# NSA key/value compression MLP in the mixer: weights made stationary, the two compressions run as one staged generator

A Trainium2 kernel in Tile, reviewed for correctness before it was run.

## The reference

~~~python
import numpy as np
import jax
import jax.numpy as jnp
from jax import lax
D_MODEL = 1024
BATCH = 1
SEQ = 512
DEPTH = 2
HEAD_DIM = 64
N_MIX_HEADS = D_MODEL // HEAD_DIM
MIX_WIDTH = N_MIX_HEADS * HEAD_DIM
NSA_HEADS = N_MIX_HEADS // 2
FOX_HEADS = N_MIX_HEADS // 4
SB_HEADS = N_MIX_HEADS - NSA_HEADS - FOX_HEADS
NSA_KV_GROUPS = 2
NSA_HEADS_PER_GROUP = NSA_HEADS // NSA_KV_GROUPS
NSA_CMP_LEN = 32
NSA_CMP_STRIDE = 16
NSA_CMP_HIDDEN = 128
NSA_SLC_LEN = 64
NSA_TOP_N = 16
NSA_WINDOW = 512
NSA_N_BRANCHES = 3
NSA_Q_BLOCK = 32
Q_BLOCK = 128
ROPE_THETA = 10000.0
RMS_EPS = 1e-6
PLE_DIM = 256
D_FF = -(-(8 * D_MODEL) // (3 * 256)) * 256
NEG_INF = -1e30
FORCE = 1e9
TINY = 1e-20
_NSA_KV = NSA_KV_GROUPS * HEAD_DIM
IN_SPLITS = (
    NSA_HEADS * HEAD_DIM,
    _NSA_KV, _NSA_KV,
    _NSA_KV, _NSA_KV,
    _NSA_KV, _NSA_KV,
    NSA_HEADS * NSA_N_BRANCHES,
    FOX_HEADS * HEAD_DIM, FOX_HEADS * HEAD_DIM, FOX_HEADS * HEAD_DIM,
    FOX_HEADS,
    SB_HEADS * HEAD_DIM, SB_HEADS * HEAD_DIM, SB_HEADS * HEAD_DIM,
)
IN_WIDTH = sum(IN_SPLITS)
kernel_name = "hybrid_nsa_fox_stickbreaking_parallel_heads"
def rms_norm(x, g):
    xf = x.astype(jnp.float32)
    y = xf * lax.rsqrt(jnp.mean(xf * xf, axis=-1, keepdims=True) + RMS_EPS)
    return (y * g.astype(jnp.float32)).astype(x.dtype)
def rope(x, positions):
    half = x.shape[-1] // 2
    inv_freq = ROPE_THETA ** (-jnp.arange(half, dtype=jnp.float32) / half)
    ang = positions.astype(jnp.float32)[..., None] * inv_freq
    cos = jnp.cos(ang)[:, :, None, :]
    sin = jnp.sin(ang)[:, :, None, :]
    xf = x.astype(jnp.float32)
    x1, x2 = xf[..., :half], xf[..., half:]
    return jnp.concatenate([x1 * cos - x2 * sin, x2 * cos + x1 * sin], axis=-1).astype(x.dtype)
def masked_softmax(logits, mask):
    l = jnp.where(mask, logits, NEG_INF)
    m = jnp.max(l, axis=-1, keepdims=True)
    e = jnp.where(mask, jnp.exp(l - m), 0.0)
    return e / jnp.maximum(jnp.sum(e, axis=-1, keepdims=True), TINY)
def compress_blocks(kv, pos_emb, w1, w2):
    b, s, g, d = kv.shape
    n_cmp = (s - NSA_CMP_LEN) // NSA_CMP_STRIDE + 1
    idx = np.arange(n_cmp)[:, None] * NSA_CMP_STRIDE + np.arange(NSA_CMP_LEN)[None, :]
    blocks = kv[:, idx] + pos_emb[:, None, :]
    blocks = blocks.transpose(0, 1, 3, 2, 4).reshape(b, n_cmp, g, NSA_CMP_LEN * d)
    return jax.nn.gelu(blocks @ w1) @ w2
def nsa_attention(q, k_cmp, v_cmp, k_slc, v_slc, k_win, v_win, gates,
                  pos_k, w1_k, w2_k, pos_v, w1_v, w2_v):
    b, s, h, d = q.shape
    g_, hpg, tq, win = NSA_KV_GROUPS, NSA_HEADS_PER_GROUP, NSA_Q_BLOCK, NSA_WINDOW
    scale = d ** -0.5
    kc = compress_blocks(k_cmp, pos_k, w1_k, w2_k)
    vc = compress_blocks(v_cmp, pos_v, w1_v, w2_v)
    n_cmp = kc.shape[1]
    cmp_start = np.arange(n_cmp) * NSA_CMP_STRIDE
    cmp_end = jnp.asarray(cmp_start + NSA_CMP_LEN - 1)
    n_blk = s // NSA_SLC_LEN
    n_sel = min(NSA_TOP_N, n_blk)
    blk_start = np.arange(n_blk) * NSA_SLC_LEN
    overlap = jnp.asarray(((cmp_start[:, None] < blk_start[None, :] + NSA_SLC_LEN)
                           & (cmp_start[:, None] + NSA_CMP_LEN > blk_start[None, :])).astype(np.float32))
    ks_blocks = k_slc.reshape(b, n_blk, NSA_SLC_LEN, g_, d).transpose(0, 3, 1, 2, 4)
    vs_blocks = v_slc.reshape(b, n_blk, NSA_SLC_LEN, g_, d).transpose(0, 3, 1, 2, 4)
    pad = ((0, 0), (win, 0), (0, 0), (0, 0))
    kw_pad = jnp.pad(k_win, pad)
    vw_pad = jnp.pad(v_win, pad)
    b_idx = jnp.arange(b)[:, None, None, None]
    g_idx = jnp.arange(g_)[None, :, None, None]
    blk_ids = jnp.arange(n_blk)
    win_off = jnp.arange(win + tq)
    slc_off = jnp.arange(NSA_SLC_LEN)
    def step(args):
        q_blk, g_blk, q0 = args
        t = q0 + jnp.arange(tq)
        qg = q_blk.reshape(b, tq, g_, hpg, d)
        s_c = jnp.einsum('btghd,bngd->bghtn', qg, kc).astype(jnp.float32) * scale
        p_c = masked_softmax(s_c, cmp_end[None, :] <= t[:, None])
        o_c = jnp.einsum('bghtn,bngd->btghd', p_c.astype(vc.dtype), vc)
        imp = jnp.einsum('bghtn,nj->bgtj', p_c, overlap)
        cur = t // NSA_SLC_LEN
        valid = blk_ids[None, :] <= cur[:, None]
        forced = ((blk_ids[None, :] == 0) | (blk_ids[None, :] == cur[:, None])
                  | (blk_ids[None, :] == cur[:, None] - 1))
        score = jnp.where(forced, FORCE, jnp.where(valid, imp, -FORCE))
        _, sel = lax.top_k(score, n_sel)
        ks = ks_blocks[b_idx, g_idx, sel]
        vs = vs_blocks[b_idx, g_idx, sel]
        s_s = jnp.einsum('btghd,bgtnkd->bghtnk', qg, ks).astype(jnp.float32) * scale
        kpos = sel[..., None] * NSA_SLC_LEN + slc_off
        mask_s = (kpos <= t[:, None, None])[:, :, None].reshape(b, g_, 1, tq, n_sel * NSA_SLC_LEN)
        p_s = masked_softmax(s_s.reshape(b, g_, hpg, tq, n_sel * NSA_SLC_LEN), mask_s)
        p_s = p_s.reshape(b, g_, hpg, tq, n_sel, NSA_SLC_LEN)
        o_s = jnp.einsum('bghtnk,bgtnkd->btghd', p_s.astype(vs.dtype), vs)
        kw = lax.dynamic_slice_in_dim(kw_pad, q0, win + tq, axis=1)
        vw = lax.dynamic_slice_in_dim(vw_pad, q0, win + tq, axis=1)
        s_pos = q0 - win + win_off
        diff = t[:, None] - s_pos[None, :]
        mask_w = (diff >= 0) & (diff < win) & (s_pos[None, :] >= 0)
        s_w = jnp.einsum('btghd,bkgd->bghtk', qg, kw).astype(jnp.float32) * scale
        p_w = masked_softmax(s_w, mask_w)
        o_w = jnp.einsum('bghtk,bkgd->btghd', p_w.astype(vw.dtype), vw)
        gt = g_blk.reshape(b, tq, g_, hpg, NSA_N_BRANCHES)
        o = gt[..., 0:1] * o_c + gt[..., 1:2] * o_s + gt[..., 2:3] * o_w
        return o.reshape(b, tq, h, d)
    nqb = s // tq
    q_b = q.reshape(b, nqb, tq, h, d).swapaxes(0, 1)
    g_b = gates.reshape(b, nqb, tq, h, NSA_N_BRANCHES).swapaxes(0, 1)
    starts = jnp.arange(nqb, dtype=jnp.int32) * tq
    out = lax.map(step, (q_b, g_b, starts))
    return out.swapaxes(0, 1).reshape(b, s, h, d)
def forgetting_attention(q, k, v, log_f):
    b, s, h, d = q.shape
    scale = d ** -0.5
    c = jnp.cumsum(log_f.astype(jnp.float32), axis=1).transpose(0, 2, 1)
    s_idx = jnp.arange(s)
    def step(args):
        q_blk, c_blk, q0 = args
        t = q0 + jnp.arange(Q_BLOCK)
        logits = (jnp.einsum('bthd,bshd->bhts', q_blk, k).astype(jnp.float32) * scale
                  + c_blk[..., None] - c[:, :, None, :])
        p = masked_softmax(logits, s_idx[None, :] <= t[:, None])
        return jnp.einsum('bhts,bshd->bthd', p.astype(v.dtype), v)
    nqb = s // Q_BLOCK
    q_b = q.reshape(b, nqb, Q_BLOCK, h, d).swapaxes(0, 1)
    c_b = c.reshape(b, h, nqb, Q_BLOCK).transpose(2, 0, 1, 3)
    starts = jnp.arange(nqb, dtype=jnp.int32) * Q_BLOCK
    out = lax.map(step, (q_b, c_b, starts))
    return out.swapaxes(0, 1).reshape(b, s, h, d)
def stick_breaking_attention(q, k, v):
    b, s, h, d = q.shape
    scale = d ** -0.5
    s_idx = jnp.arange(s)
    def step(args):
        q_blk, q0 = args
        t = q0 + jnp.arange(Q_BLOCK)
        z = jnp.einsum('bthd,bshd->bhts', q_blk, k).astype(jnp.float32) * scale
        mask = s_idx[None, :] < t[:, None]
        log_rest = jnp.where(mask, jax.nn.log_sigmoid(-z), 0.0)
        after = lax.cumsum(log_rest, axis=3, reverse=True) - log_rest
        a = jnp.where(mask, jnp.exp(jax.nn.log_sigmoid(z) + after), 0.0)
        return jnp.einsum('bhts,bshd->bthd', a.astype(v.dtype), v)
    nqb = s // Q_BLOCK
    q_b = q.reshape(b, nqb, Q_BLOCK, h, d).swapaxes(0, 1)
    starts = jnp.arange(nqb, dtype=jnp.int32) * Q_BLOCK
    out = lax.map(step, (q_b, starts))
    return out.swapaxes(0, 1).reshape(b, s, h, d)
def setup_inputs(seed: int = 0) -> dict:
    key = jax.random.key(seed)
    ks = jax.random.split(key, 24)
    f32 = jnp.float32
    L = DEPTH
    def nrm(k, shape, scale):
        return jax.random.normal(k, shape, f32) * scale
    cmp_in = NSA_CMP_LEN * HEAD_DIM
    return {
        "x": nrm(ks[0], (BATCH, SEQ, D_MODEL), 1.0),
        "p": nrm(ks[1], (DEPTH, BATCH, SEQ, PLE_DIM), 1.0),
        "positions": jnp.tile(jnp.arange(SEQ, dtype=jnp.int32)[None, :], (BATCH, 1)),
        "norm_mix": 1.0 + nrm(ks[2], (L, D_MODEL), 0.02),
        "w_in": nrm(ks[3], (L, D_MODEL, IN_WIDTH), D_MODEL ** -0.5),
        "b_nsa_gate": nrm(ks[4], (L, NSA_HEADS * NSA_N_BRANCHES), 0.1),
        "b_forget": 2.0 + nrm(ks[5], (L, FOX_HEADS), 0.5),
        "nsa_cmp_pos_k": nrm(ks[6], (L, NSA_CMP_LEN, HEAD_DIM), 0.1),
        "nsa_cmp_w1_k": nrm(ks[7], (L, cmp_in, NSA_CMP_HIDDEN), cmp_in ** -0.5),
        "nsa_cmp_w2_k": nrm(ks[8], (L, NSA_CMP_HIDDEN, HEAD_DIM), NSA_CMP_HIDDEN ** -0.5),
        "nsa_cmp_pos_v": nrm(ks[9], (L, NSA_CMP_LEN, HEAD_DIM), 0.1),
        "nsa_cmp_w1_v": nrm(ks[10], (L, cmp_in, NSA_CMP_HIDDEN), cmp_in ** -0.5),
        "nsa_cmp_w2_v": nrm(ks[11], (L, NSA_CMP_HIDDEN, HEAD_DIM), NSA_CMP_HIDDEN ** -0.5),
        "head_norm": 1.0 + nrm(ks[12], (L, MIX_WIDTH), 0.02),
        "w_out": nrm(ks[13], (L, MIX_WIDTH, D_MODEL), MIX_WIDTH ** -0.5),
        "norm_ffn": 1.0 + nrm(ks[14], (L, D_MODEL), 0.02),
        "w_ffn_gate": nrm(ks[15], (L, D_MODEL, D_FF), D_MODEL ** -0.5),
        "w_ffn_up": nrm(ks[16], (L, D_MODEL, D_FF), D_MODEL ** -0.5),
        "w_ffn_down": nrm(ks[17], (L, D_FF, D_MODEL), D_FF ** -0.5),
        "norm_ple": 1.0 + nrm(ks[18], (L, D_MODEL), 0.02),
        "w_ple_proj": nrm(ks[19], (L, PLE_DIM, D_MODEL), PLE_DIM ** -0.5),
        "w_ple_gate": nrm(ks[20], (L, D_MODEL, D_MODEL), D_MODEL ** -0.5),
        "norm_final": 1.0 + nrm(ks[21], (D_MODEL,), 0.02),
    }
def reference(x, p, positions, norm_mix, w_in, b_nsa_gate, b_forget,
              nsa_cmp_pos_k, nsa_cmp_w1_k, nsa_cmp_w2_k,
              nsa_cmp_pos_v, nsa_cmp_w1_v, nsa_cmp_w2_v,
              head_norm, w_out, norm_ffn, w_ffn_gate, w_ffn_up, w_ffn_down,
              norm_ple, w_ple_proj, w_ple_gate, norm_final):
    b, s, _ = x.shape
    offsets = [int(o) for o in np.cumsum(IN_SPLITS)[:-1]]
    def heads(a, n):
        return a.reshape(b, s, n, HEAD_DIM)
    h = x
    for i in range(DEPTH):
        hn = rms_norm(h, norm_mix[i])
        proj = hn @ w_in[i]
        (nq, nkc, nvc, nks, nvs, nkw, nvw, ngate,
         fq, fk, fv, ff, sq, sk, sv) = jnp.split(proj, offsets, axis=-1)
        nq = rope(heads(nq, NSA_HEADS), positions)
        nkc = rope(heads(nkc, NSA_KV_GROUPS), positions)
        nks = rope(heads(nks, NSA_KV_GROUPS), positions)
        nkw = rope(heads(nkw, NSA_KV_GROUPS), positions)
        gates = jax.nn.sigmoid(ngate.reshape(b, s, NSA_HEADS, NSA_N_BRANCHES)
                               + b_nsa_gate[i].reshape(NSA_HEADS, NSA_N_BRANCHES))
        o_nsa = nsa_attention(nq, nkc, heads(nvc, NSA_KV_GROUPS), nks, heads(nvs, NSA_KV_GROUPS),
                              nkw, heads(nvw, NSA_KV_GROUPS), gates,
                              nsa_cmp_pos_k[i], nsa_cmp_w1_k[i], nsa_cmp_w2_k[i],
                              nsa_cmp_pos_v[i], nsa_cmp_w1_v[i], nsa_cmp_w2_v[i])
        log_f = jax.nn.log_sigmoid((ff + b_forget[i]).astype(jnp.float32))
        o_fox = forgetting_attention(heads(fq, FOX_HEADS), heads(fk, FOX_HEADS),
                                     heads(fv, FOX_HEADS), log_f)
        o_sb = stick_breaking_attention(heads(sq, SB_HEADS), heads(sk, SB_HEADS), heads(sv, SB_HEADS))
        o = jnp.concatenate([o_nsa, o_fox, o_sb], axis=2)
        o = rms_norm(o, head_norm[i].reshape(N_MIX_HEADS, HEAD_DIM))
        h = h + o.reshape(b, s, MIX_WIDTH) @ w_out[i]
        hn = rms_norm(h, norm_ffn[i])
        h = h + (jax.nn.silu(hn @ w_ffn_gate[i]) * (hn @ w_ffn_up[i])) @ w_ffn_down[i]
        gate = jax.nn.sigmoid(rms_norm(h, norm_ple[i]) @ w_ple_gate[i])
        h = h + (p[i] @ w_ple_proj[i]) * gate
    return rms_norm(h, norm_final)
_drawn_inputs = setup_inputs
def setup_inputs(seed=0):
    import zlib
    import numpy as np
    out = dict(_drawn_inputs(seed))
    spreads = {}
    factors = {'b_nsa_gate': 2.994,
     'nsa_cmp_pos_k': 4.877,
     'head_norm': 2.91,
     'norm_ffn': 4.128,
     'norm_ple': 8.0,
     'norm_final': 2.774}
    for name, (base, spread) in spreads.items():
        noise = np.random.default_rng([zlib.crc32(name.encode()), seed]).standard_normal(out[name].shape)
        drawn = base * np.exp(spread * noise) if base else spread * noise
        out[name] = jnp.asarray(drawn.astype(out[name].dtype))
    for name, factor in factors.items():
        out[name] = (out[name] * factor).astype(out[name].dtype)
    return out
~~~

## The kernel before

This version passed the check below.

Parts that the change does not touch are left out, as marked.

~~~python
import contextlib
import math
from contextlib import ExitStack
import concourse.bass as bass
import concourse.tile as tile
from concourse import mybir
from concourse._compat import with_exitstack
from concourse.masks import make_identity
F32 = mybir.dt.float32
F32R = mybir.dt.float32r
BF16 = mybir.dt.bfloat16
I32 = mybir.dt.int32
AF = mybir.ActivationFunctionType
ALU = mybir.AluOpType
AX = mybir.AxisListType
PSUM = bass.MemoryType.PSUM
P = 128
S = 512
D = 1024
NT = S // P
KD = D // P
HD = 64
FF = 2816
NF = FF // P
PLE = 256
EPS = 1e-6
NEG = -1e30
TINY = 1e-20
SCALE = HD ** -0.5
THETA = 10000.0
SCRATCH = 1024
LN_EXP = "natural_log_exp_and_others"
C_NQ, C_NKC, C_NVC, C_NKS, C_NVS, C_NKW, C_NVW, C_NG = 0, 512, 640, 768, 896, 1024, 1152, 1280
C_FQ, C_FK, C_FV, C_FF, C_SQ, C_SK, C_SV = 1304, 1560, 1816, 2072, 2076, 2332, 2588
# ... lines 35 to 43 left out
):
# ... lines 45 to 50 left out
    const = ctx.enter_context(tc.tile_pool(name="const", bufs=1))
    hpool = ctx.enter_context(tc.tile_pool(name="hpool", bufs=1))
    wpool = ctx.enter_context(tc.tile_pool(name="wpool", bufs=1))
    upool = ctx.enter_context(tc.tile_pool(name="upool", bufs=1))
    small = ctx.enter_context(tc.tile_pool(name="small", bufs=6))
    ps = ctx.enter_context(tc.tile_pool(name="ps", bufs=1, space=PSUM))
    def bank(tag, shape=(P, 512), dt=F32, name=None):
        bufs = {"d": 2, "s": 3, "t": 2, "o": 1}[tag]
        return ps.tile(list(shape), dt, name=name or f"ps_{tag}", tag=tag, bufs=bufs)
    def utile(shape, dt=F32R, name="u"):
        return upool.tile(list(shape), dt, name=name, tag="u", bufs=15)
# ... lines 62 to 68 left out
    def etile(name="e"):
        return upool.tile([P, 512], F32, name=name, tag="e", bufs=4)
    def eftile(name="ef"):
        return upool.tile([P, 256], F32, name=name, tag="ef", bufs=3)
    def ptile(name="p"):
        return upool.tile([P, 512], F32, name=name, tag="p", bufs=6)
    def sptile(name="sp", dt=F32R):
        return upool.tile([P, 512], dt, name=name, tag="sp", bufs=2)
    def swtile(name="sw"):
        return upool.tile([P, 512], F32R, name=name, tag="sw", bufs=4)
    OFE, OFN, OFP = 100, 50, 200
# ... lines 80 to 87 left out
    def run(*gens):
        for g in gens:
            for _ in g:
                pass
    def chain(*gens):
        for g in gens:
            yield from g
# ... lines 95 to 100 left out
    h = hpool.tile([P, NT, D], F32, name="h")
    posi = const.tile([P, NT], I32, name="posi")
# ... lines 103 to 111 left out
    ident = const.tile([P, P], F32, name="ident")
    make_identity(nc, ident)
    epsb = const.tile([P, 1], F32, name="epsb")
    ve.memset(epsb, EPS)
    mhalf = const.tile([P, 1], F32, name="mhalf")
    ve.memset(mhalf, -0.5)
    tcos = const.tile([P, NT, HD // 2], F32, name="tcos")
    tsin = const.tile([P, NT, HD // 2], F32, name="tsin")
# ... lines 120 to 147 left out
    def load_raw(view, k, c):
        raw = wpool.tile([P, 1024], F32, name="wraw", tag="wraw", bufs=3)
        nc.sync.dma_start(raw[:, :k * c].rearrange("p (k c) -> p k c", k=k), view)
        return raw
    def halves(raw, whl, lo, n):
        se.activation(whl[:, 0], raw[:, lo:lo + n], AF.Copy)
        turn[0] += 1
        eng = ge if turn[0] % lo_turn[0] == 0 else ve
        eng.tensor_tensor(whl[:, 1], raw[:, lo:lo + n], f(whl[:, 0]), op=ALU.subtract)
    def split(raw, lo, n):
        whl = wpool.tile([P, 2, 560], F32R, name="whl", tag="whl", bufs=5)[:, :, :n]
# ... lines 159 to 243 left out
    junk = const.tile([P, 768 + 512], BF16, name="junk")
    def square_sum(tt, lo, hi):
        ss = small.tile([P, 1], F32, name="ss", tag="ss" if lo else "ssa")
# ... lines 247 to 250 left out
    def begin_rms(tt, n):
        ms = small.tile([P, 1], F32, name="msr")
# ... lines 253 to 258 left out
    def rms_rows(tt):
# ... lines 260 to 262 left out
        if n < D:
            ms, rs = rs, small.tile([P, 1], F32, name="rsr")
# ... lines 265 to 271 left out
    def normed(g):
        first = last_act[0] is None
        for tt in range(NT):
# ... lines 275 to 282 left out
            for kh in range(2):
                c = slice(kh * 512, (kh + 1) * 512)
                if kh == 0 and hg is not None:
                    xn = hg
                    with act_after:
                        se.activation(xn, hg, AF.Copy, scale=rs)
                else:
                    xn = ptile("xn") if hg is None else sptile("xn", F32)
                    with dve_after if kh else dve_first:
                        ve.scalar_tensor_tensor(xn, h[:, tt, c], rs, g[:, c], op0=ALU.mult, op1=ALU.mult)
                yield tt, kh, xn
        done.clear()
    def norm_T():
        g = next_gain.pop()
        xT = [[utile([P, 4, S], name=f"xT{i}{j}") for j in range(2)] for i in range(2)]
        with prio(OFN if last_act[0] else 5000):
            for tt, kh, xn in normed(g):
                pt = bank("t", (P, 4, P), name="xnT")
                for j in range(4):
                    te.transpose(pt[:, j, :], xn[:, j * P:(j + 1) * P], ident)
                hi, lo = (xT[kh][j][:, :, tt * P:(tt + 1) * P] for j in range(2))
                if kh == 0 and "first tile" not in latest:
                    ve.tensor_copy(hi, pt)
                else:
                    last_act[0] = se.activation(hi, pt, AF.Copy)
                if tt == 0 and kh == 1:
                    latest["first tile"] = last_act[0]
                latest["xT"] = ve.tensor_tensor(lo, pt, f(hi), op=ALU.subtract)
        def act(k, half, tt=None):
            t = xT[k // 4][half][:, k % 4, :]
# ... lines 313 to 315 left out
    def heads(acc, c, n):
        return acc[:, c:c + n * HD].rearrange("p (h d) -> p h d", d=HD)
    def rope(acc, c, nh, tt, out, dup=1):
        v = acc[:, c:c + nh * HD].rearrange("p (h t d) -> p h t d", h=nh, t=2)
        a = eftile("rot_a")[:, :nh * HD].rearrange("p (h t d) -> p h t d", h=nh, t=2)
        b = eftile("rot_b")[:, :nh * HD].rearrange("p (h t d) -> p h t d", h=nh, t=2)
        hh = HD // 2
        cosb = tcos[:, tt, None, None, :].to_broadcast([P, nh, 2, hh])
        sinb = tsin[:, tt, None, :].to_broadcast([P, nh, hh])
        ve.tensor_tensor(a, v, cosb, op=ALU.mult)
        for t in range(2):
            ve.tensor_tensor(b[:, :, t, :], v[:, :, 1 - t, :], sinb, op=ALU.mult)
        for t, op in ((0, ALU.subtract), (1, ALU.add)):
            at, bt, ot = a[:, :, t, :], b[:, :, t, :], out[..., t * hh:(t + 1) * hh]
            if dup > 1:
                at, bt = (z[:, :, None].to_broadcast([P, nh, dup, hh]) for z in (at, bt))
            ve.tensor_tensor(ot, at, bt, op=op)
    def split_heads(src, nh, scale=1.0):
        t = sptile("heads")[:, :nh * 2 * HD].rearrange("p (h t d) -> p h t d", h=nh, t=2)
        se.activation(t[:, :, 0, :], src, AF.Copy, scale=scale)
        ve.scalar_tensor_tensor(t[:, :, 1, :], src, scale, f(t[:, :, 0, :]), op0=ALU.mult, op1=ALU.subtract)
        return t
    def split_v(src, dst):
        se.activation(dst[:, :, 0, :], src, AF.Copy)
        ve.tensor_tensor(dst[:, :, 1, :], src, f(dst[:, :, 0, :]), op=ALU.subtract)
    flip = [0]
    def copy_r(dst, src):
        flip[0] += 1
        if flip[0] % 2:
            se.activation(dst, src, AF.Copy)
        else:
            ve.tensor_copy(dst, src)
    def stack(t, nh, dsts):
        pt = bank("t", (P, 4, P), F32R, name="stk")
        for j in range(nh):
            te.transpose(pt[:, j, :], t[:, j].rearrange("p t d -> p (t d)"), identr)
        j = 0
        for dst, n in dsts:
            copy_r(dst, f(pt[:, j:j + n, :]))
            j += n
    def swap(src):
        t = swtile()
        nc.sync.dma_start(f(t[0:HD]), f(src[HD:P]))
        nc.sync.dma_start(f(t[HD:P]), f(src[0:HD]))
        return t
    def mixer(i):
        xact = norm_T()
        with tc.issue_after(last_act[0].ins):
            se.preload_act_table_set(LN_EXP)
        kcv = utile([P, 1920], name="kcv")
        kc1 = kcv[:, 0:448].rearrange("p (g n) -> p g n", g=2)
        kc2 = kcv[:, 448:896].rearrange("p (g n) -> p g n", g=2)
        vc = kcv[:, 896:1920].rearrange("p (g h c) -> p g h c", g=2, h=4)
        ge.memset(f(kcv[:, 0:896]), 0.0)
        ckv = [utile([P, 2, 528], F32, name=f"ckv{j}") for j in range(2)]
        for t in ckv:
            ge.memset(t[:, :, S:], 0.0)
        def evac_c(tt, acc):
            dup = sptile("dup", F32).rearrange("p (w g u d) -> p w g u d", w=2, g=2, u=2)
            rope(acc, 0, 2, tt, dup[:, 0], dup=2)
            se.activation(dup[:, 1], heads(acc, 128, 2)[:, :, None].to_broadcast([P, 2, 2, HD]), AF.Copy)
            pt = bank("t", (P, 4, P), name="ckvT")
            for j in range(4):
                te.transpose(pt[:, j, :], dup[:, j // 2, j % 2].rearrange("p u d -> p (u d)"), ident)
            for j in range(2):
                se.activation(ckv[j][:, :, tt * P:(tt + 1) * P], pt[:, 2 * j:2 * j + 2, :], AF.Copy)
        def compress(which, pos, w1, w2):
            pe = etile("pe")[:16, :P]
            nc.sync.dma_start(pe, pos.rearrange("(a b) d -> a (b d)", b=2))
            w2s = etile("w2s")[:, :2 * HD].rearrange("p (u d) -> p u d", u=2)
            nc.sync.dma_start(w2s[:, 0, :], w2)
            pt = bank("t", (P, 4, P), name="posT")
            te.transpose(pt[:, 0, :16], pe, ident[:16, :16])
            peT = small.tile([P, 16], F32, name="peT", bufs=2)
            se.activation(peT, pt[:, 0, :16], AF.Copy)
            blk = utile([P, 16, 2, 32], F32, name="blk")
            tv = ckv[which].rearrange("p g (n l) -> p g n l", l=16)
            for par in range(2):
                r = slice(par * HD, (par + 1) * HD)
                for hf in range(2):
                    src = tv[r, :, hf:hf + 32, par::2].rearrange("p g n l -> p l g n")
                    ve.tensor_tensor(blk[r, 8 * hf:8 * hf + 8], src,
                                     peT[r, 8 * hf:8 * hf + 8][:, :, None, None].to_broadcast([HD, 8, 2, 32]),
                                     op=ALU.add)
            bhl = utile([P, 2, 16, 64], name="bhl")
            bf = blk.rearrange("p l g n -> p l (g n)")
            se.activation(bhl[:, 0], bf, AF.Copy)
            ve.tensor_tensor(bhl[:, 1], bf, f(bhl[:, 0]), op=ALU.subtract)
            acc = bank("o", name="cmp1")
            for u in range(0, 16, 8):
                src = w1[u * P:(u + 8) * P, :].rearrange("(l p) j -> p l j", p=P)
                raw = load_raw(src, 8, P)
                for q in range(2):
                    whl = split(raw, q * 512, 512)
                    wv = whl.rearrange("p t (l j) -> p t l j", j=P)
                    for j in range(4):
                        l = u + 4 * q + j
                        for t in range(2):
                            te.matmul(acc[:64, :256], lhsT=bhl[:, t, l, :], rhs=wv[:, :, j, :],
                                      start=(l == 0 and t == 0), stop=(l == 15 and t == 1))
                    yield 8 * 256
            x1 = etile("x1")[:64].rearrange("p (a b) -> p a b", b=P)
            xx, yy, zz = x1[:, 0], x1[:, 1], x1[:, 2]
            se.activation(yy, acc[:64, P:2 * P], AF.Copy)
            ve.tensor_tensor(xx, acc[:64, :P], yy, op=ALU.add)
            ve.tensor_tensor(yy, xx, xx, op=ALU.mult)
            ve.tensor_scalar(yy, yy, 0.044715, 1.0, op0=ALU.mult, op1=ALU.add)
            ve.tensor_tensor(yy, yy, xx, op=ALU.mult)
            ve.tensor_scalar(yy, yy, -2.0 * math.sqrt(2.0 / math.pi), 80.0, op0=ALU.mult, op1=ALU.min)
            se.activation(yy, yy, AF.Exp)
            ve.tensor_scalar(yy, yy, 1.0, None, op0=ALU.add)
            ve.reciprocal(zz, yy)
            ve.tensor_tensor(xx, xx, zz, op=ALU.mult)
            yield 256
            pt = bank("t", (P, 4, P), name="gT")
            te.transpose(pt[:, 0, :64], xx, ident[:64, :64])
            gT = etile("gT")
            if which == 0:
                ve.tensor_copy(w2s[:, 1, :], w2s[:, 0, :])
                se.activation(gT[:, :64], pt[:, 0, :64], AF.Copy)
                po = bank("t", name="kcT")[:, :64].rearrange("p (g n) -> p g n", g=2)
                te.matmul(po, lhsT=w2s.rearrange("p u d -> p (u d)"),
                          rhs=gT[:, :64].rearrange("p (g n) -> p g n", g=2), start=True, stop=True)
                hi = sptile("kchi")[:, :64].rearrange("p (g n) -> p g n", g=2)
                se.activation(hi, po, AF.Copy)
                for dst, ha, la in ((kc1, 0, HD), (kc2, HD, 0)):
                    ve.tensor_copy(dst[ha:ha + HD, :, 96:P], f(hi[ha:ha + HD]))
                    ve.tensor_tensor(dst[la:la + HD, :, 96:P], po[la:la + HD], f(hi[la:la + HD]), op=ALU.subtract)
            else:
                gT4 = gT[:, :256].rearrange("p (g h n) -> p g h n", g=2, h=4)
                se.activation(gT4, pt[:, 0, :64].rearrange("p (g n) -> p g n", g=2)[:, :, None]
                              .to_broadcast([P, 2, 4, 32]), AF.Copy)
                po = bank("t", name="vcd")[:, :2 * HD].rearrange("p (g d) -> p g d", g=2)
                for g in range(2):
                    te.matmul(po[:, g, :], lhsT=gT4[:, g].rearrange("p h n -> p (h n)"), rhs=w2s[:, 0, :],
                              start=True, stop=True)
                hl = sptile("vchl")[:, :4 * HD].rearrange("p (t g d) -> p t g d", t=2, g=2)
                se.activation(hl[:, 0], po, AF.Copy)
                ve.tensor_tensor(hl[:, 1], po, f(hl[:, 0]), op=ALU.subtract)
                for g in range(2):
                    for t in range(2):
                        ve.tensor_tensor(vc[:, g, :, t * HD:(t + 1) * HD],
                                         f(hl[:, t, g, :])[:, None].to_broadcast([P, 4, HD]),
                                         headrow[:, :, None].to_broadcast([P, 4, HD]), op=ALU.mult)
            yield 256
        def evac_T(tiles, which, sc):
            def evac(j, acc):
                for hd, (ha, la) in enumerate(((0, HD), (HD, 0))):
                    dst = tiles[j][:, hd, which, :]
                    src = acc[ha:ha + HD]
                    se.activation(dst[ha:ha + HD], src, AF.Copy, scale=sc)
                    ve.scalar_tensor_tensor(dst[la:la + HD], src, sc, f(dst[ha:ha + HD]), op0=ALU.mult,
                                            op1=ALU.subtract)
            return evac
        hg = etile("hg")[:8, :P]
        nc.sync.dma_start(hg, head_norm[i].rearrange("(a b) -> a b", b=P))
        pt = bank("t", (P, 4, P), name="hgT")
        te.transpose(pt[:, 0, :8], hg, ident[:8, :8])
        hgT = small.tile([P, 8], F32, name="hgT", bufs=1)
        se.activation(hgT, pt[:, 0, :8], AF.Copy)
        pairs, on_tiles = {}, Lazy(lambda j: utile([P, 2, 2, S], name=f"on{j}"))
        def new_pair(pr):
            pairs[pr] = upool.tile([P, S], F32, name="pair", tag="pair", bufs=1)
        def head_out(head, o):
            pr, hf = divmod(head, 2)
            if hf == 0:
                new_pair(pr)
            b = etile("obot")
            se.activation(b[:HD], o[HD:P, :], AF.Copy)
            ve.tensor_tensor(pairs[pr][hf * HD:(hf + 1) * HD], o[:HD, :], b[:HD], op=ALU.add)
            if hf == 1:
                norm_pair(pr)
        def pair_out(pr, half, o):
            if half == 0:
                new_pair(pr)
            b = etile("obot").rearrange("p (t x q) -> p t x q", t=2, x=2)
            se.activation(b[:HD], o[HD:P], AF.Copy)
            dst = pairs[pr].rearrange("p (h t q) -> p h t q", h=2, t=2)
            for x in range(2):
                ve.tensor_tensor(dst[x * HD:(x + 1) * HD, half], o[:HD, :, x], b[:HD, :, x], op=ALU.add)
            if half == 1:
                norm_pair(pr)
        def norm_pair(pr):
            pair = pairs[pr]
            pm = bank("t", name="ms")
            sq = etile("sq")
            se.activation(sq, pair, AF.Square)
            te.matmul(pm, lhsT=ones2, rhs=sq, start=True, stop=True)
            rs = etile("rs")
            se.activation(rs, pm, AF.Ln, bias=epsb, scale=1.0 / HD)
            se.activation(rs, rs, AF.Exp, scale=-0.5)
            ve.scalar_tensor_tensor(pair, pair, hgT[:, pr:pr + 1], rs, op0=ALU.mult, op1=ALU.mult)
            dst = on_tiles[pr // 2][:, :, pr % 2, :]
            se.activation(dst[:, 0], pair, AF.Copy)
            ge.tensor_tensor(dst[:, 1], pair, f(dst[:, 0]), op=ALU.subtract)
        sqk = Lazy(lambda j: utile([P, 2, 2, S], name=f"sqk{j}"))
        svs = Lazy(lambda j: utile([P, 4, NT, 2, HD], name="sv"))
        def sb_heads():
            groups = (((3, 256, 0), (2, 256, 256)), ((1, 128, 0),), ((0, 0, 0),))
            items = []
            for hd in range(4):
                parts = {}
                for grp in groups:
                    items.append(dict(hd=hd, grp=grp, n=sum(S - q0 for _, q0, _ in grp), parts=parts))
            k2s, outs = {}, {}
            def scores(it):
# ... lines 522 to 524 left out
                q, k, k2 = sqk[hd // 2][:, hd % 2, 0, :], sqk[hd // 2][:, hd % 2, 1, :], k2s[hd]
                z, n = bank("s", name="z"), it["n"]
                it["z"] = z
                for kt, q0, c in it["grp"]:
                    w = S - q0
                    kc = slice(kt * P, (kt + 1) * P)
                    if kt == 2:
                        with tc.issue_after(first.ins):
                            te.matmul(z[:, c:c + w], lhsT=k[:, kc], rhs=q[:, q0:], start=False, stop=False,
                                      skip_group_check=True)
                    else:
                        first = te.matmul(z[:, c:c + w], lhsT=k[:, kc], rhs=q[:, q0:], start=True, stop=False,
                                          skip_group_check=True)
                    te.matmul(z[:, c:c + w], lhsT=k2[:, kc], rhs=q[:, q0:], start=False, stop=False,
                              skip_group_check=True)
                    m = smaskb if kt == 3 else smaskb[:, P:]
                    te.matmul(z[:, c:c + m.shape[1]], lhsT=identb, rhs=m, start=False, stop=False,
                              skip_group_check=True)
                l = etile("sbl")
                se.activation(l[:, :n], z[:, :n], AF.Abs)
                se.activation(l[:, :n], l[:, :n], AF.Exp, scale=-1.0)
                se.activation(l[:, :n], l[:, :n], AF.Ln, bias=1.0)
                ve.scalar_tensor_tensor(l[:, :n], z[:, :n], 0.0, l[:, :n], op0=ALU.max, op1=ALU.add)
                sa = utile([P, 2, 2, 512], name="spa")
                it["sp"], it["ah"] = sp, ah = sa[:, 0], sa[:, 1]
                se.activation(sp[:, 0, :n], l[:, :n], AF.Copy)
                ve.tensor_tensor(sp[:, 1, :n], l[:, :n], f(sp[:, 0, :n]), op=ALU.subtract)
                for kt, q0, c in it["grp"]:
                    it["parts"][kt] = (sp, q0, c)
            def rests(it):
# ... lines 555 to 566 left out
                ve.tensor_tensor(ah[:, 1, :n], a[:, :n], f(ah[:, 0, :n]), op=ALU.subtract)
            def values(it):
                hd, ah = it["hd"], it["ah"]
                if hd not in outs:
# ... lines 571 to 593 left out
        lf = small.tile([P, NT, 4], F32, name="lf", bufs=1)
        bfg = small.tile([P, 4], F32, name="bfg", bufs=1)
# ... lines 596 to 599 left out
        def forget_rows():
            l1 = small.tile([P, NT, 4], F32, name="l1", bufs=1)
# ... lines 602 to 626 left out
        def softmaxes(items):
            look, lag = 3, 2
            def scores(it):
# ... lines 630 to 637 left out
                mx, sm, rc = (small.tile([P, 4], F32, name=x)[:, :k] for x in ("mx", "sm", "rc"))
# ... lines 639 to 671 left out
        def fox_heads():
# ... lines 673 to 675 left out
            def fox_items(hd):
                ready, tiles, out = {}, {}, []
                def item(half, qi):
# ... lines 679 to 689 left out
                    def dst():
                        return (tiles[half][:, j, :qt + 1, qi * P:(qi + 1) * P] for j in range(2))
                    def values():
                        if half == 0:
                            out.append(bank("o", name="fo"))
# ... lines 695 to 718 left out
        gt = small.tile([P, NT, 24], F32, name="gt", bufs=1)
        bng = small.tile([P, 24], F32, name="bng", bufs=1)
# ... lines 721 to 742 left out
        def cmp_maps(g, pc):
# ... lines 744 to 760 left out
            mx = small.tile([P, 16], F32, name="cmx", bufs=2)
# ... lines 762 to 765 left out
            sm = small.tile([P, 16], F32, name="csm", bufs=2)
            ve.tensor_reduce(sm, e3, axis=AX.X, op=ALU.add)
            ve.tensor_scalar(sm, sm, TINY, None, op0=ALU.max)
            rc = small.tile([P, NT, 4], F32, name="crc", bufs=2)
# ... lines 770 to 781 left out
        def nsa_heads(g):
# ... lines 783 to 789 left out
            def pair_items(pr):
                def item(qt, heads, brs):
                    n, qc = (qt + 1) * P, slice(qt * P, (qt + 1) * P)
                    half, first, last = qt // 2, heads[0] == 0, heads[-1] == 1
                    def scores():
# ... lines 795 to 797 left out
                        if first:
                            tiles[qt, brs] = utile([P, 2, len(brs), qt + 1, 2, P], name="pT")
                        w = len(brs) * n
                        b0 = brs[0]
                        return [(u * w, w, q[:, qc], nk[:, g, b0:b0 + len(brs), :n])
                                for u, x in enumerate(heads) for q in (nq[g][:, 2 * pr + x, :], swapped[2 * pr + x])]
                    def dst():
                        for j in range(2):
                            pT = tiles[qt, brs][:, j].rearrange("p b t x q -> p (b t) x q")
                            yield pT[:, :, heads[0], :] if len(heads) == 1 else pT.rearrange("p b x q -> p x b q")
                    def values():
                        pT = tiles[qt, brs]
                        if (pr, half) not in outs:
                            outs[pr, half] = o = bank("o", (P, 2, 2, P), name="no")
                            for x in range(2):
                                for j in range(2):
                                    te.matmul(o[:, :, x, :], lhsT=vc[:, g, 2 * pr + x, :],
                                              rhs=pc[:, j, half * 256:(half + 1) * 256], start=(x == 0 and j == 0),
                                              stop=False, skip_group_check=True)
                        o = outs[pr, half]
                        for u, br in enumerate(brs):
                            for kt in range(qt + 1):
                                for j in range(2):
                                    te.matmul(o[:, qt % 2], lhsT=nv5[:, g, br, kt].rearrange("p t d -> p (t d)"),
                                              rhs=pT[:, j, u, kt], start=False,
                                              stop=(br == 1 and kt == qt and j == 1), skip_group_check=True)
                        if qt % 2 and brs[-1] == 1:
                            pair_out(2 * g + pr, half, o)
                        return 512 * (qt + 1) * len(brs)
                    gates = [gt[:, qt, c + br:c + br + 1] for c in (3 * (4 * g + 2 * pr + x) + 1 for x in heads)
                             for br in brs]
                    return dict(qt=qt, k=len(heads) * len(brs), scores=scores, gates=gates, dst=dst,
                                values=values if last else None)
                tiles = {}
                return ([item(0, (0, 1), (0, 1))] + [item(1, (x,), (0, 1)) for x in range(2)]
                        + [item(qt, (x,), (br,)) for qt in (2, 3) for br in range(2) for x in range(2)])
            yield from softmaxes([it for pr in range(2) for it in pair_items(pr)])
        def add_h(c0, last=True):
            def evac(tt, acc):
                ve.tensor_tensor(h[:, tt, c0:c0 + 512], h[:, tt, c0:c0 + 512], acc, op=ALU.add)
                if last and c0 == 0:
                    begin_rms(tt, 512)
            return evac
# ... lines 841 to 844 left out
        def call(fn):
            fn()
            yield 1
        def load_wo(ks):
            for k in ks:
                wo[k] = utile([P, 2, D], name=f"wo{k}")
                halves(load_raw(w_out[i, k * P:(k + 1) * P, None, :], 1, D), wo[k], 0, D)
                yield 3000
        def part(name):
            if name == "KC":
# ... lines 855 to 859 left out
            if name == "SK":
                return project_T(xact, w, C_SK, evac_T(sqk, 1, 1.0), "so")
            if name == "SV":
                return project(xact, w, allk, C_SV, 256, lambda tt, acc: split_v(heads(acc, 0, 4), svs[0][:, :, tt]))
            if name == "FQ":
                return project_T(xact, w, C_FQ, evac_T(fqk, 0, SCALE), "dd")
            if name == "FK":
                return project_T(xact, w, C_FK, evac_T(fqk, 1, 1.0), "td")
            if name == "FV":
                return project_rows(xact, w, allk, C_FV, 260, evac_fv)
            if name == "FR":
                return call(lambda: rows.extend(forget_rows()))
            if name == "GT":
                return call(gates)
            if name == "NKS":
                return project(xact, w, allk, C_NKS, 256, evac_nkv(0))
            if name == "NKW":
                return project_rows(xact, w, allk, C_NKW, 280, evac_nkv(1))
            if name == "NQ0":
                return project(xact, w, allk, C_NQ, 256, evac_nq(0))
            if name == "NQ1":
                return project(xact, w, allk, C_NQ + 256, 256, evac_nq(1))
            if name[0] == "W":
                ks = [int(k) for k in name[2:]]
                if name[1] == "O":
                    return load_wo(ks)
                return project_rows(on_act, w_out[i], ks, 512 * int(name[1]), 512, add_h(512 * int(name[1]), False))
        def size(name):
            if name in ("FR", "GT"):
                return 1
            if name[0] == "W":
                return 3000 * len(name[2:]) if name[1] == "O" else 12 * 512 * len(name[2:])
            return 96 * {"FV": 260, "NKW": 280}.get(name, 256)
        attention = {"cmp": lambda: (chain(compress(0, pos_k[i], w1_k[i], w2_k[i]),
                                           compress(1, pos_v[i], w1_v[i], w2_v[i])), 18000),
                     "sb": lambda: (sb_heads(), 48000),
                     "fox": lambda: (fox_heads(), 50000),
                     "nsa0": lambda: (nsa_heads(0), 80000),
                     "nsa1": lambda: (nsa_heads(1), 120000)}
        spec = "KC;cmp:SQ,SK,SV;sb:NKS,NKW,GT,NQ0;nsa0:NQ1,FV,FQ;nsa1:FR,FK,W067;fox:W167,W00123,W10123;45"
        for phase, ph in enumerate(spec.split(";")[:-1]):
            lo_turn[0] = int("221111"[phase])
            att, _, fill = ph.rpartition(":")
            fill = fill.split(",")
            streams = []
            if att:
                at = [attention[x]() for x in att.split("+")]
                streams.append((chain(*[g for g, _ in at]), sum(t for _, t in at)))
            streams.append((chain(*[part(x) for x in fill]), sum(size(x) for x in fill)))
            weave(*streams)
        last = [int(k) for k in spec.split(";")[-1]]
        run(load_wo([k for k in last if k not in wo]))
        load_gain(norm_ffn[i])
        for t2 in range(0, NT, 2):
            accs = [bank(t, name="acco") for t in "ddss"]
            for ks in (last[:-1], last[-1:]):
                for j in range(4):
                    tt, c = t2 + j // 2, j % 2 * 512
                    for k in ks:
                        mm3(accs[j], on_act(k, 0, tt), on_act(k, 1, tt), wo[k][:, 0, c:c + 512], wo[k][:, 1, c:c + 512],
                            k == last[0], k == last[-1])
                    if ks[-1] == last[-1]:
                        add_h(c)(tt, accs[j])
        return add_h
    def feed_forward(i, add_h, between):
        lo_turn[0] = 2
        xact = norm_T()
        hidden = []
        for fp in range(NF // 2):
            hid = utile([P, 2, 2, S], name="hid")
            hidden.append(hid)
            tags = "ddss" if fp % 2 == 0 else "stto"
            accs = [bank(t, name=f"gu{j}") for j, t in enumerate(tags)]
            def part(w, a2, ks, cols):
                for k, (hi, lo) in ks:
                    for j in range(2):
                        cs = slice(j * P, (j + 1) * P)
                        m = mm3(a2[j][:, cols], hi[:, cs], lo[:, cs], xact(k, 0)[:, cols], xact(k, 1)[:, cols],
                                k == 0 and cols.start == 0, k == KD - 1)
                        if k == 0 and cols.start == 0:
                            first.append(m.ins)
            for wi, w in enumerate((w_ffn_gate[i], w_ffn_up[i])):
                ws = enumerate(weights(w, allk, fp * 256, 256, 2))
                first = []
                if fp == 0:
                    ws = list(ws)
                    part(w, accs[2 * wi:2 * wi + 2], ws, slice(0, 256))
                    with tc.issue_after(first[1]):
                        part(w, accs[2 * wi:2 * wi + 2], ws, slice(256, 512))
                else:
                    part(w, accs[2 * wi:2 * wi + 2], ws, slice(0, 512))
            for j in range(2):
                sg = etile("sg")
                se.activation(sg, accs[j], AF.Silu)
                ve.tensor_tensor(sg, sg, accs[2 + j], op=ALU.mult)
                se.activation(hid[:, 0, j, :], sg, AF.Copy)
                ge.tensor_tensor(hid[:, 1, j, :], sg, f(hid[:, 0, j, :]), op=ALU.subtract)
        def hact(k, half, tt):
            return hidden[k // 2][:, half, k % 2, tt * P:(tt + 1) * P]
        for c, tags in ((0, "ddss"), (512, "stto")):
            if c:
# ... lines 961 to 964 left out
    def layer_embedding(i):
        we = []
        with prio(OFP):
            pT = utile([P, 2, 2, S], name="pleT")
            for tt in range(NT):
                pe = etile("ple")[:, :PLE]
                nc.sync.dma_start(pe, p[i, 0, tt * P:(tt + 1) * P, :])
                pt = bank("t", (P, 4, P), name="pleTp")
                for j in range(2):
                    te.transpose(pt[:, j, :], pe[:, j * P:(j + 1) * P], ident)
                t = pT[:, :, :, tt * P:(tt + 1) * P]
                se.activation(t[:, 0], pt[:, 0:2], AF.Copy)
                ve.tensor_tensor(t[:, 1], pt[:, 0:2], f(t[:, 0]), op=ALU.subtract)
            def pact(k, half, tt):
                return pT[:, half, k, tt * P:(tt + 1) * P]
            for c in (0, 512):
                t = utile([P, 2, D], name="we")
                halves(load_raw(w_ple_proj[i, :, c:c + 512].rearrange("(k p) c -> p k c", p=P), 2, 512), t, 0, D)
                we.append(t.rearrange("p t (k c) -> p t k c", k=2))
        banks, opened = {}, {}
        def embed(ci):
# ... lines 986 to 1042 left out
    with tc.issue_after(ranged.ins), tc.issue_after(latest["pow"].ins):
        identr = const.tile([P, P], F32R, name="identr")
        ve.tensor_copy(identr, ident)
        identb = const.tile([P, P], BF16, name="identb")
        ve.tensor_copy(identb, ident)
        cmaskb = const.tile([P, P], BF16, name="cmaskb")
# ... lines 1049 to 1051 left out
        smaskb = const.tile([P, 2 * P], BF16, name="smaskb")
# ... lines 1053 to 1056 left out
        amask = const.tile([P, NT, 32], BF16, name="amask")
        bmask = const.tile([P, NT, 32], BF16, name="bmask")
# ... lines 1059 to 1066 left out
        negtri = const.tile([P, P], F32R, name="negtri")
        ve.tensor_copy(negtri, tmp)
        negone = const.tile([P, P], F32R, name="negone")
        ve.memset(negone.bitcast(F32), -1.0)
        ones2 = const.tile([P, P], F32, name="ones2")
# ... lines 1072 to 1074 left out
        headrow = const.tile([P, 4], F32, name="headrow")
        ve.tensor_reduce(headrow, ident.rearrange("p (h n) -> p h n", n=32), axis=AX.X, op=ALU.add)
        headsel = const.tile([P, 4], F32, name="headsel")
# ... lines 1078 to 1085 left out
_INS = ["x", "p", "positions", "norm_mix", "w_in", "b_nsa_gate", "b_forget",
# ... lines 1087 to 1089 left out
def kernel(**inputs):
# ... lines 1091 to 1095 left out
    for name in _INS:
# ... lines 1097 to 1102 left out
        args.append(nc.dram_tensor(f"in_{name}_dram", a.shape, mybir.dt.from_np(a.dtype), kind="ExternalInput").ap())
    args.append(nc.dram_tensor("out_0_dram", (S, D), F32, kind="ExternalOutput").ap())
# ... lines 1105 to 1109 left out
~~~

## The change

The change restructures the two-layer compression MLP that makes the compressed NSA keys and values. The first layer now uses the weight halves as the stationary operand and the blocked activations as the moving one. The hidden vector therefore comes out with hidden units on partitions, and the transpose before the second layer disappears. Keys and values share one generator that prepares both block tiles, runs both hidden layers and then writes `kc1`, `kc2` and `vc`, with new yield weights spreading these steps over the SQ, SK and SV projections.

~~~diff
--- before.py
+++ after.py
@@ -378,77 +378,81 @@
             for j in range(4):
                 te.transpose(pt[:, j, :], dup[:, j // 2, j % 2].rearrange("p u d -> p (u d)"), ident)
             for j in range(2):
                 se.activation(ckv[j][:, :, tt * P:(tt + 1) * P], pt[:, 2 * j:2 * j + 2, :], AF.Copy)
-        def compress(which, pos, w1, w2):
-            pe = etile("pe")[:16, :P]
-            nc.sync.dma_start(pe, pos.rearrange("(a b) d -> a (b d)", b=2))
-            w2s = etile("w2s")[:, :2 * HD].rearrange("p (u d) -> p u d", u=2)
-            nc.sync.dma_start(w2s[:, 0, :], w2)
-            pt = bank("t", (P, 4, P), name="posT")
-            te.transpose(pt[:, 0, :16], pe, ident[:16, :16])
-            peT = small.tile([P, 16], F32, name="peT", bufs=2)
-            se.activation(peT, pt[:, 0, :16], AF.Copy)
-            blk = utile([P, 16, 2, 32], F32, name="blk")
-            tv = ckv[which].rearrange("p g (n l) -> p g n l", l=16)
-            for par in range(2):
-                r = slice(par * HD, (par + 1) * HD)
+        def compress():
+            state = []
+            def blocks(which, pos, w1, w2):
+                pe = etile("pe")[:16, :P]
+                nc.sync.dma_start(pe, pos.rearrange("(a b) d -> a (b d)", b=2))
+                w2s = small.tile([P, 2, HD], F32, name="w2s", bufs=2)
+                nc.sync.dma_start(w2s[:, 0, :], w2)
+                pt = bank("t", (P, 4, P), name="posT")
+                te.transpose(pt[:, 0, :16], pe, ident[:16, :16])
+                peT = small.tile([P, 16], F32, name="peT", bufs=2)
+                se.activation(peT, pt[:, 0, :16], AF.Copy)
+                blk = utile([P, 16, 2, 32], F32, name="blk")
+                tv = ckv[which].rearrange("p g (n l) -> p g n l", l=16)
                 for hf in range(2):
-                    src = tv[r, :, hf:hf + 32, par::2].rearrange("p g n l -> p l g n")
-                    ve.tensor_tensor(blk[r, 8 * hf:8 * hf + 8], src,
-                                     peT[r, 8 * hf:8 * hf + 8][:, :, None, None].to_broadcast([HD, 8, 2, 32]),
-                                     op=ALU.add)
-            bhl = utile([P, 2, 16, 64], name="bhl")
-            bf = blk.rearrange("p l g n -> p l (g n)")
-            se.activation(bhl[:, 0], bf, AF.Copy)
-            ve.tensor_tensor(bhl[:, 1], bf, f(bhl[:, 0]), op=ALU.subtract)
-            acc = bank("o", name="cmp1")
-            for u in range(0, 16, 8):
-                src = w1[u * P:(u + 8) * P, :].rearrange("(l p) j -> p l j", p=P)
-                raw = load_raw(src, 8, P)
-                for q in range(2):
-                    whl = split(raw, q * 512, 512)
-                    wv = whl.rearrange("p t (l j) -> p t l j", j=P)
-                    for j in range(4):
-                        l = u + 4 * q + j
-                        for t in range(2):
-                            te.matmul(acc[:64, :256], lhsT=bhl[:, t, l, :], rhs=wv[:, :, j, :],
-                                      start=(l == 0 and t == 0), stop=(l == 15 and t == 1))
-                    yield 8 * 256
-            x1 = etile("x1")[:64].rearrange("p (a b) -> p a b", b=P)
-            xx, yy, zz = x1[:, 0], x1[:, 1], x1[:, 2]
-            se.activation(yy, acc[:64, P:2 * P], AF.Copy)
-            ve.tensor_tensor(xx, acc[:64, :P], yy, op=ALU.add)
-            ve.tensor_tensor(yy, xx, xx, op=ALU.mult)
-            ve.tensor_scalar(yy, yy, 0.044715, 1.0, op0=ALU.mult, op1=ALU.add)
-            ve.tensor_tensor(yy, yy, xx, op=ALU.mult)
-            ve.tensor_scalar(yy, yy, -2.0 * math.sqrt(2.0 / math.pi), 80.0, op0=ALU.mult, op1=ALU.min)
-            se.activation(yy, yy, AF.Exp)
-            ve.tensor_scalar(yy, yy, 1.0, None, op0=ALU.add)
-            ve.reciprocal(zz, yy)
-            ve.tensor_tensor(xx, xx, zz, op=ALU.mult)
-            yield 256
-            pt = bank("t", (P, 4, P), name="gT")
-            te.transpose(pt[:, 0, :64], xx, ident[:64, :64])
-            gT = etile("gT")
-            if which == 0:
+                    for par in range(2):
+                        r = slice(par * HD, (par + 1) * HD)
+                        src = tv[r, :, hf:hf + 32, par::2].rearrange("p g n l -> p l g n")
+                        ve.tensor_tensor(blk[r, 8 * hf:8 * hf + 8], src,
+                                         peT[r, 8 * hf:8 * hf + 8][:, :, None, None].to_broadcast([HD, 8, 2, 32]),
+                                         op=ALU.add)
+                bhl = utile([P, 2, 16, 64], name="bhl")
+                bf = blk.rearrange("p l g n -> p l (g n)")
+                for hf in range(2):
+                    r = slice(8 * hf, 8 * hf + 8)
+                    se.activation(bhl[:, 0, r], bf[:, r], AF.Copy)
+                    ve.tensor_tensor(bhl[:, 1, r], bf[:, r], f(bhl[:, 0, r]), op=ALU.subtract)
+                state.append((w1, w2s, bhl))
+            def hidden(which):
+                w1, w2s, bhl = state[which]
+                acc = bank("o", name="cmp1")
+                for u in range(0, 16, 8):
+                    src = w1[u * P:(u + 8) * P, :].rearrange("(l p) j -> p l j", p=P)
+                    raw = load_raw(src, 8, P)
+                    for q in range(2):
+                        wv = split(raw, q * 512, 512).rearrange("p t (l j) -> p t l j", j=P)
+                        for j in range(4):
+                            l = u + 4 * q + j
+                            te.matmul(acc[:, :P], lhsT=wv[:, 0, j], rhs=bhl[:, :, l, :], start=(l == 0), stop=False,
+                                      skip_group_check=True)
+                            te.matmul(acc[:, :64], lhsT=wv[:, 1, j], rhs=bhl[:, 0, l, :], start=False,
+                                      stop=(l == 15), skip_group_check=True)
+                        yield 8 * 128
+                x1 = etile("x1")
+                xx, yy, zz = x1[:, 0:64], x1[:, 64:128], x1[:, 128:192]
+                se.activation(yy, acc[:, 64:128], AF.Copy)
+                ve.tensor_tensor(xx, acc[:, 0:64], yy, op=ALU.add)
+                ve.tensor_tensor(yy, xx, xx, op=ALU.mult)
+                ve.tensor_scalar(yy, yy, 0.044715, 1.0, op0=ALU.mult, op1=ALU.add)
+                ve.tensor_tensor(yy, yy, xx, op=ALU.mult)
+                ve.tensor_scalar(yy, yy, -2.0 * math.sqrt(2.0 / math.pi), 80.0, op0=ALU.mult, op1=ALU.min)
+                se.activation(yy, yy, AF.Exp)
+                ve.tensor_scalar(yy, yy, 1.0, None, op0=ALU.add)
+                ve.reciprocal(zz, yy)
+                gx = x1[:, 256:512].rearrange("p (g h n) -> p g h n", g=2, h=4)
+                nh = 4 if which else 1
+                ve.tensor_tensor(gx[:, :, :nh], *(t.rearrange("p (g n) -> p g n", g=2)[:, :, None]
+                                                  .to_broadcast([P, 2, nh, 32]) for t in (xx, zz)), op=ALU.mult)
+                state[which] = w2s, gx
+            def keys():
+                w2s, gx = state[0]
                 ve.tensor_copy(w2s[:, 1, :], w2s[:, 0, :])
-                se.activation(gT[:, :64], pt[:, 0, :64], AF.Copy)
                 po = bank("t", name="kcT")[:, :64].rearrange("p (g n) -> p g n", g=2)
-                te.matmul(po, lhsT=w2s.rearrange("p u d -> p (u d)"),
-                          rhs=gT[:, :64].rearrange("p (g n) -> p g n", g=2), start=True, stop=True)
+                te.matmul(po, lhsT=w2s.rearrange("p u d -> p (u d)"), rhs=gx[:, :, 0], start=True, stop=True)
                 hi = sptile("kchi")[:, :64].rearrange("p (g n) -> p g n", g=2)
                 se.activation(hi, po, AF.Copy)
                 for dst, ha, la in ((kc1, 0, HD), (kc2, HD, 0)):
                     ve.tensor_copy(dst[ha:ha + HD, :, 96:P], f(hi[ha:ha + HD]))
                     ve.tensor_tensor(dst[la:la + HD, :, 96:P], po[la:la + HD], f(hi[la:la + HD]), op=ALU.subtract)
-            else:
-                gT4 = gT[:, :256].rearrange("p (g h n) -> p g h n", g=2, h=4)
-                se.activation(gT4, pt[:, 0, :64].rearrange("p (g n) -> p g n", g=2)[:, :, None]
-                              .to_broadcast([P, 2, 4, 32]), AF.Copy)
+            def values():
+                w2s, gx = state[1]
                 po = bank("t", name="vcd")[:, :2 * HD].rearrange("p (g d) -> p g d", g=2)
                 for g in range(2):
-                    te.matmul(po[:, g, :], lhsT=gT4[:, g].rearrange("p h n -> p (h n)"), rhs=w2s[:, 0, :],
+                    te.matmul(po[:, g, :], lhsT=gx[:, g].rearrange("p h n -> p (h n)"), rhs=w2s[:, 0, :],
                               start=True, stop=True)
                 hl = sptile("vchl")[:, :4 * HD].rearrange("p (t g d) -> p t g d", t=2, g=2)
                 se.activation(hl[:, 0], po, AF.Copy)
                 ve.tensor_tensor(hl[:, 1], po, f(hl[:, 0]), op=ALU.subtract)
@@ -456,9 +460,19 @@
                     for t in range(2):
                         ve.tensor_tensor(vc[:, g, :, t * HD:(t + 1) * HD],
                                          f(hl[:, t, g, :])[:, None].to_broadcast([P, 4, HD]),
                                          headrow[:, :, None].to_broadcast([P, 4, HD]), op=ALU.mult)
-            yield 256
+            blocks(0, pos_k[i], w1_k[i], w2_k[i])
+            yield 5000
+            blocks(1, pos_v[i], w1_v[i], w2_v[i])
+            yield 3000
+            yield from hidden(0)
+            yield 2500
+            yield from hidden(1)
+            yield 500
+            keys()
+            yield 2500
+            values()
         def evac_T(tiles, which, sc):
             def evac(j, acc):
                 for hd, (ha, la) in enumerate(((0, HD), (HD, 0))):
                     dst = tiles[j][:, hd, which, :]
@@ -889,10 +903,9 @@
                 return 1
             if name[0] == "W":
                 return 3000 * len(name[2:]) if name[1] == "O" else 12 * 512 * len(name[2:])
             return 96 * {"FV": 260, "NKW": 280}.get(name, 256)
-        attention = {"cmp": lambda: (chain(compress(0, pos_k[i], w1_k[i], w2_k[i]),
-                                           compress(1, pos_v[i], w1_v[i], w2_v[i])), 18000),
+        attention = {"cmp": lambda: (compress(), 24000),
                      "sb": lambda: (sb_heads(), 48000),
                      "fox": lambda: (fox_heads(), 50000),
                      "nsa0": lambda: (nsa_heads(0), 80000),
                      "nsa1": lambda: (nsa_heads(1), 120000)}
~~~

## The check

The check is the build for the chip, then a run in the instruction-level simulator with its race detector on. The run must end, and the outputs must be finite and agree with the reference within bounds. The ways it can end:

A. it passes
B. a data race: two accesses to the same memory (SBUF, PSUM or DRAM) that nothing orders, a PSUM bank conflict among them
C. a semaphore race: a wait that different increments can meet, or an increment or clear that is not ordered with a wait and can change what the wait sees
D. deadlock or hang: instructions wait on each other for ever, whether the build finds the cycle, the simulator stops, or the run times out
E. NaN or inf turns up in an output or on the way
F. wrong values: finite, but they differ from the reference by more than the check allows
G. a read of memory that was never written or still holds another tile's data, or an access out of bounds
H. the build refuses the kernel: no space, an operand or instruction that the hardware rules do not allow, or a check of the builder such as low-precision accumulation
I. the chip stops the program with an error

## The review, before the run

**Accumulation in `cmp1`.**
- `lhsT=wv[:, 0, j]` is [128, 128] and `rhs=bhl[:, :, l, :]` is [128, 2, 64]. Columns 0:64 collect Whi·Bhi and columns 64:128 collect Whi·Blo.
- The second matmul adds Wlo·Bhi to `acc[:, :64]`. The sum of the halves is the three-term product; only lo·lo is dropped, which is negligible.
- The only `start` is at l == 0 and covers all 128 columns, so every later matmul finds its written bits set. Each `[:, :64]` write overlaps its neighbours, so none can move ahead of the start.
- Columns 64:128 never get `stop=True`. On the chip the stop flag has no observable effect (the Trainium skill, PSUM page). `sb_heads` already reads `z` after matmuls with `stop=False, skip_group_check=True`.

**Layout.**
- `xx`, `yy` and `zz` take columns 0:192 of `x1`; `gx` takes 256:512. They do not overlap.
- For keys only `gx[:, :, 0]` is written (nh = 1), and only that is read. For values all four copies are written before `gx[:, g]` becomes a [128, 128] `lhsT`.
- Partitions are hidden units, matching the rows of `w2`. No unwritten column is read.
- The add that forms `xx` has one PSUM input, as before. The broadcast multiply has three free dimensions, as `rope` already does.

**Block tiles.** The four `(hf, par)` writes cover all of `blk`. Each half of `bhl` is made from the matching eight l rows, and both halves exist before `hidden` runs.

**Slots, tag "u" (15).** Four xT, `kcv`, two `ckv`, two `blk`, two `bhl`, two `sqk` and `sv` make 14 even if nothing is freed. It fits.

**Slots, tag "e" (4).** `w2s` left this tag. `x1` of keys lives until `keys()` and `x1` of values until `values()`; with a brief `pe` that is at most three.

**`w2s`.** Both tiles are live together, and `bufs=2` covers that. The next layer waits for release.

**Bank "o" (one slot) against the weave.** `SK` uses tags "so", so its "o" accumulator competes with `cmp1`.
- With the new weights `hidden(0)` starts at 8000/24000 = 0.333, exactly where SK begins (24576/73728). Its steps fall near 0.333, 0.376, 0.419 and 0.461, with the evacuation at 0.504. `hidden(1)` starts at 0.608.
- If `cmp1` writes first, SK's "o" matmuls wait and hold one or two of the five `whl` tiles. The rest carry `cmp1` to its end.
- If SK writes first, `cmp1` can hold four `whl` tiles. That leaves one for SK's remaining weights, assuming two k rows per 512-wide split. SK's last split is near 0.583, before `hidden(1)` asks for one, so it still drains.
- The margin is thin, but no cycle follows. The old version also overlapped these two accumulators.

**SBUF space.** `w2s` adds 2 × 512 = 1024 bytes per partition.
- Visible tags sum to about 161 KB (decimal) for `upool`, 16 for `h` and 35 for `wpool`, about 212 in all. Constants add about 8 and small tiles about 2 to 3.
- A gain tile, if it has its own slot, adds 4. That gives at most about 227 KB before the new 1 KB.
- The SBUF page of the Trainium skill gives 224 KiB (229 KB) active, and `SCRATCH = 1024` suggests a reduced descriptor carveout. It should fit, but the hidden lines prevent an exact count.

**Ordering.** Every producer and consumer uses pool tiles, so Tile supplies the waits. There are no manual semaphores. The code after the last yield runs when the generator is exhausted.

**Numerics.** The GELU steps are unchanged. With 8 blocks and a top-16 limit every block is selected, so small rounding changes cannot flip a choice.

**Least trusted:** the single "o" slot shared by `cmp1` and SK with five `whl` buffers, then the SBUF total.

Chances: A 81%, B 1%, C 1%, D 6%, E 1%, F 3%, G 1%, H 6%, I 0%.

Forecast: A

## The result

The version passed the check. It also gave the right result on a Trainium2 chip.

## Which parts matter

Each of these was run through the same check:

- the change without its part at lines 460 to 460 (from `yield 256`) of the kernel before: read memory that it had not written, or went out of bounds ("RuntimeError: Attempt to read data for sbuf tensor kcv_275 (id: 48) accessed memory that's uninitialized")

## Why

**The driver.** In the new form `compress()` first sets up `state` and defines `blocks`, `hidden`, `keys` and `values` without calling them. The work starts in the lines that replaced the last `yield 256`, from `blocks(0, pos_k[i], w1_k[i], w2_k[i])` to `values()`.

The run without that part decides this point. There the generator defines its helpers, yields once and ends. `ge.memset(f(kcv[:, 0:896]), 0.0)` covers `kc1` and `kc2`, but `vc` is `kcv[:, 896:1920]` and only `values()` writes it. The attention still uses `vc[:, g, 2 * pr + x, :]` as `lhsT`. The tool reported a read of `kcv_275` that "accessed memory that's uninitialized". Zeroed keys alone would not have been unwritten memory, so a driver that dropped only `keys()` should give wrong values instead (not run).

**Accumulation in `cmp1`.** At l == 0 the first matmul has `start=True` and writes `acc[:, :P]`, all 128 columns. Everything later has `start=False` and lands on columns already marked written.
- Every later write overlaps the first, so tile dependencies keep it behind. `sb_heads` uses `tc.issue_after(first.ins)` at a place where the columns are disjoint.
- Had the second matmul at l == 0 also carried `start=True`, the PSUM page of the Trainium skill says it would clear the written bits of the whole bank. At l == 1 columns 64:128 would then overwrite their first term and lose it (not run).

**The moved layout.** The accumulator is now hidden unit by block. The evacuation follows: `acc[:, 64:128]` plus `acc[:, 0:64]`. Keeping the old `P:2 * P` bounds would have read PSUM columns this group never writes (not run). Hidden units on partitions match the rows of `w2`, so `gx` feeds the second layer with no transpose.

**Partial writes of `gx`.** For keys `nh` is 1, so only `gx[:, :, 0]` is written, and `keys()` reads exactly that. For values `nh` is 4, so the 128-column `lhsT=gx[:, g]` is full. A fixed `nh = 1` would leave three quarters of that operand unwritten (not run).

**Lifetimes.** Both `w2s` tiles are alive from `blocks` to `keys()` and `values()`.
- They have `bufs=2` in `small`, at 512 bytes each.
- The two `x1` tiles, which hold `gx`, take two of the four "e" slots. Two `w2s` tiles left in "e" would have filled all four (not run).
- Tag "u" needs at most 14 of its 15 slots over this phase by the visible tiles.

The build and the run confirm that these fit and drain.

**What stays open.** `weave`, `project_T` and the rest of the left-out lines are not visible. The pass shows that the one "o" slot and the five `whl` slots do not deadlock in this order. It does not show how close `SK` and `cmp1` come to each other, nor whether other yield weights would drain too. No timing is shown.

## On a chip

The result states that this version also gave the right result on a Trainium2 chip, so the values are confirmed there for that run. A group whose written bits another `start` clears gives wrong numbers with no error, so on a chip only the comparison with a reference would catch that fault in `cmp1`. Speed on the chip is not shown.

## The review in hindsight

The forecast was right. The deciding steps were the accumulation check ("The only `start` is at l == 0 and covers all 128 columns") and the check that the partly written `gx` is read only where it was written ("For keys only `gx[:, :, 0]` is written (nh = 1), and only that is read").

One gap is real. The review checked that no unwritten column is read inside the new stages, but did not trace the output tile `kcv`. The memset stops at column 896, so `vc` depends entirely on `values()`, which runs after the last `yield`. The review's line "The code after the last yield runs when the generator is exhausted" touches this without naming what would be left unwritten. The run with the driver left out failed exactly there.

The "o" slot argument reached the right end, but on an assumed split size and pacing from fractions of the stated totals. The pass agrees with its conclusion and does not test the fractions. The SBUF total was likewise closed by the build and not by the count.

## What to carry to other kernels

When straight-line generator code is turned into named stages plus a driver, list every output tile with the stage that first writes it, and check that the driver reaches that stage. A memset that covers only part of a tile leaves the rest to the stages that write it, and here dropping the driver showed up as an uninitialised read of that tile. When matmul operands are swapped so that two terms of different width share a bank, check which matmul is issued first there, that it alone has `start` and either covers all columns of the group or stays ahead of every matmul on the other columns, that no other group is open in that bank when it is issued, and that the evacuation's column bounds moved with the layout.
